# A change to a kernel

A Trainium2 kernel in Tile. Each change is traced through the code before it is run; then its result is given, and at the end why.

## The inputs

From the reference program:

~~~python
D_MODEL = 1024
BATCH = 1
SEQ = 512
DEPTH = 1
ATTN_HEADS = 8
ATTN_KV_HEADS = 2
ATTN_GROUP = ATTN_HEADS // ATTN_KV_HEADS
ATTN_HEAD_DIM = 64
ATTN_WIDTH = ATTN_HEADS * ATTN_HEAD_DIM
KV_WIDTH = ATTN_KV_HEADS * ATTN_HEAD_DIM
WINDOW = 128
ATTN_BLOCK = 128
HGRN_HEADS = 4
HGRN_DK = 128
HGRN_DV = 128
HGRN_WIDTH = HGRN_HEADS * HGRN_DK
HGRN_V_WIDTH = HGRN_HEADS * HGRN_DV
HGRN_CHUNK = 32
N_BRANCHES = 2
IN_WIDTH = ATTN_WIDTH + 2 * KV_WIDTH + 2 * HGRN_WIDTH + 2 * HGRN_V_WIDTH + N_BRANCHES * D_MODEL
PEER_HEADS = 8
PEER_N_KEYS = 128
PEER_N_EXPERTS = PEER_N_KEYS * PEER_N_KEYS
PEER_KEY_DIM = 128
PEER_TOPK = 16
PEER_TOKEN_BLOCK = 128
EPS = 1e-6
MASK_VALUE = -1e30
NSA_HEADS = 8
NSA_KV_GROUPS = 2
NSA_HPG = NSA_HEADS // NSA_KV_GROUPS
NSA_HEAD_DIM = 64
NSA_WIDTH = NSA_HEADS * NSA_HEAD_DIM
NSA_KV_WIDTH = NSA_KV_GROUPS * NSA_HEAD_DIM
CMP_BLOCK = 32
CMP_STRIDE = 16
CMP_HIDDEN = 128
SLC_BLOCK = 64
SLC_TOPK = 16
WINDOW_2 = 512
N_BRANCH = 3
MLA_HEADS = 8
def setup_inputs(seed=0):
    out = dict(first_inputs(seed))
    for name, value in second_inputs(seed + 1).items():
        if name != "x":
            out[name + "_2"] = value
    return out
def setup_inputs(seed=0):
    import zlib
    import numpy as np
    out = dict(_drawn_inputs(seed))
    spreads = {}
    factors = {'hgrn_lb_logits': 4.482,
     'hgrn_norm_g': 3.29,
     'norm_final_g': 2.875,
     'ada_b_2': 8.0,
     'norm_g_2': 8.0,
     'cmp_pos_2': 8.0,
     'cmp_k_w1_2': 6.258,
     'cmp_k_w2_2': 5.691,
     'q_norm_g_2': 8.0,
     'w_q_up_2': 2.933,
     'kv_norm_g_2': 8.0,
     'final_norm_g_2': 2.843}
    for name, (base, spread) in spreads.items():
        noise = np.random.default_rng([zlib.crc32(name.encode()), seed]).standard_normal(out[name].shape)
        drawn = base * np.exp(spread * noise) if base else spread * noise
        out[name] = __import__('jax').numpy.asarray(drawn.astype(out[name].dtype))
    for name, factor in factors.items():
        out[name] = (out[name] * factor).astype(out[name].dtype)
    return out
~~~

## The kernel

This version passes the check below. Parts that the changes do not touch are left out, as marked.

~~~python
import itertools
import math
from contextlib import ExitStack
import numpy as np
import concourse.bass as bass
import concourse.tile as tile
from concourse import mybir
from concourse._compat import with_exitstack
F32 = mybir.dt.float32
F32R = mybir.dt.float32r
BF = mybir.dt.bfloat16
I32 = mybir.dt.int32
# ... lines 13 to 17 left out
S = 512
# ... lines 19 to 25 left out
class Base:
# ... lines 27 to 31 left out
        self.flip, self.slot, self.slots = 0, -1, []
    def loads(self, ctx, bufs):
        self.wp = ctx.enter_context(self.tc.tile_pool(name="wp", bufs=bufs, reuse_waits="tile"))
    def splits(self, ctx, bufs, side=None):
        pool = ctx.enter_context(self.tc.tile_pool(name="pp", bufs=bufs, reuse_waits="tile", side=side))
# ... lines 37 to 49 left out
    def split(self, hi, lo, src, engine=None):
        self.nc.scalar.activation(hi, src, AF.Copy)
        (engine or self.nc.vector).tensor_tensor(lo, src, hi.bitcast(F32), op=OP.subtract)
# ... lines 53 to 55 left out
        raw = self.wp.tile([128, 1024], F32, name="raw")
        self.nc.sync.dma_start(raw[:, :n], src)
        return raw
    def parts(self, raw, n=1024, engine=None):
        self.slot = (self.slot + 1) % len(self.slots)
        pool = self.slots[self.slot]
        hi = pool.tile([128, 1024], F32R, name="whi")
        lo = pool.tile([128, 1024], F32R, name="wlo")
        self.split(hi[:, :n], lo[:, :n], raw[:, :n], engine)
        return hi, lo
    def stream(self, srcs, ahead):
        def steps():
            raws, at, nxt = [], 0, None
            for i in range(len(srcs) + 1):
                while at < min(len(srcs), i + ahead):
                    raws.append(self.fetch(*srcs[at]))
                    at += 1
# ... lines 73 to 116 left out
    def turn_half(self, h, y, tt, half, bank="tp"):
# ... lines 118 to 121 left out
        ks, ts = slice(half * 4, half * 4 + 4), slice(tt * 128, (tt + 1) * 128)
        p = p.rearrange("p (k t) -> p k t", k=4)
        self.split(h[0][:, ks, ts], h[1][:, ks, ts], p)
# ... lines 125 to 136 left out
HG_H, CH = 4, 32
def weave_us(main, fill):
    due = 0.0
    for us in main:
        due += us
        while due > 0:
            c = next(fill, None)
# ... lines 144 to 147 left out
def weave(main, fill, per):
    due = 0.0
    for cost in main:
        due += cost
        while due >= per:
            due -= per
            next(fill, None)
def block1(K):
    nc, tc, A = K.nc, K.tc, K.A
    x_v = A["x"].rearrange("(t p) d -> p t d", p=128)
    with ExitStack() as bctx:
# ... lines 159 to 164 left out
        with tc.manual_schedule(), tc.tile_pool(name="nrm", bufs=1, reuse_waits="tile") as T0:
# ... lines 166 to 187 left out
            rows = [K.bank() for _ in range(2)]
# ... lines 189 to 202 left out
            for tt in range(NT + 2):
# ... lines 204 to 212 left out
                if tt in (3, 4):
                    first.append(K.parts(raw.pop(0), engine=nc.gpsimd))
        P = bctx.enter_context(tc.tile_pool(name="b1", bufs=1))
# ... lines 216 to 238 left out
        def to_tok(pool, dst, p):
# ... lines 240 to 242 left out
            for tt in range(NT):
                ts = slice(tt * 128, (tt + 1) * 128)
                nc.tensor.transpose(p[:, ts], f[:, ts], K.ident)
            K.copy(dst, p.rearrange("p (a b) -> p a b", b=128))
        vh = P.tile([128, HG_H, NT, 128], F32, name="vh")
# ... lines 248 to 250 left out
        def fill_hgrn():
# ... lines 252 to 256 left out
            for hh in range(HG_H):
                to_tok(P, vh[:, hh], col_f())
                yield
            for hh in range(HG_H):
                K.copy(hgs[:, hh], col_f())
                yield
        actx = ExitStack()
        Q = actx.enter_context(tc.tile_pool(name="attn", bufs=1, reuse_waits="tile"))
        qT = Q.tile([128, 4, S], F32, name="qT")
        kT = Q.tile([128, S], F32, name="kT")
        av = Q.tile([128, NT, 128], F32, name="av")
        K.copy(kT, col_f())
        to_tok(P, av, col_f())
        for j in range(4):
            K.copy(qT[:, j], col_f())
        ya = [P.tile([128, 4, S], F32R, name="y_hi"), P.tile([128, 4, S], F32R, name="y_lo")]
        negm = P.tile([128, NT, 8], F32, name="negm")
        sums = P.tile([128, NT, 8], F32, name="sums")
        yo = Q.tile([128, NT, 512], F32, name="yo")
        class Pair:
            def __init__(self, tt, j, o):
                self.tt, self.j, self.o = tt, j, o
                self.k0 = max(tt - 1, 0)
                self.n = (tt + 1 - self.k0) * 128
                self.heads = [(i, j + 4 * i, slice(i * 64, (i + 1) * 64)) for i in range(2)]
            def scores(self):
                tt, n = self.tt, self.n
                sc = [K.bank("sc")[:, :n] for _ in range(2)]
                for i, hh, ps_ in self.heads:
                    nc.tensor.matmul(sc[i], qT[ps_, self.j, tt * 128:(tt + 1) * 128],
                                     kT[ps_, self.k0 * 128:(tt + 1) * 128], start=True, stop=False)
                for i, hh, ps_ in self.heads:
                    nc.tensor.matmul(sc[i], K.identb, abias[:, hh, 256 - n:], start=False, stop=True)
                m = Q.tile([128, 2], F32, name="sm_m", bufs=3)
                for i, hh, ps_ in self.heads:
                    nc.vector.tensor_reduce(m[:, i:i + 1], sc[i], axis=AX.X, op=OP.max)
                    nc.vector.tensor_scalar(m[:, i:i + 1], m[:, i:i + 1], 0.125, sinks[:, hh:hh + 1], op0=OP.mult, op1=OP.max)
                    nc.vector.tensor_scalar(negm[:, tt, hh:hh + 1], m[:, i:i + 1], -1.0, None, op0=OP.mult)
                self.p = [Q.tile([128, 256], F32, name="sm_p", bufs=2) for _ in range(2)]
                for i, hh, ps_ in self.heads:
                    nc.scalar.activation(self.p[i][:, :n], sc[i], AF.Exp, bias=negm[:, tt, hh:hh + 1], scale=0.125,
                                         accum_out=sums[:, tt, hh:hh + 1])
            def turn(self):
                self.pt = []
                for p in self.p:
                    tp = K.bank("tp")
                    for c in range(0, self.n, 128):
                        nc.tensor.transpose(tp[:, c:c + 128], p[:, c:c + 128], K.ident)
                    self.pt.append(Q.tile([128, 256], F32, name="sm_pt", bufs=4))
                    K.copy(self.pt[-1][:, :self.n], tp[:, :self.n])
            def values(self):
                for i, hh, ps_ in self.heads:
                    for c in range(self.n // 128):
                        nc.tensor.matmul(self.o[:, (2 * self.j + i) * 64:(2 * self.j + i + 1) * 64],
                                         self.pt[i][:, c * 128:(c + 1) * 128], av[:, self.k0 + c, ps_],
                                         start=c == 0, stop=(c + 1) * 128 == self.n)
                if self.j == 3:
                    finish(self.tt, self.o)
        def finish(tt, o):
            es = Q.tile([128, 8], F32, name="es", bufs=2)
            nc.vector.tensor_tensor(es, negm[:, tt], sinks, op=OP.add)
            nc.scalar.activation(es, es, AF.Exp)
            nc.vector.tensor_tensor(es, es, sums[:, tt], op=OP.add)
            nc.vector.reciprocal(es, es)
            nc.vector.tensor_tensor(yo[:, tt].rearrange("p (j g d) -> p g j d", g=2, d=64),
                                    o.rearrange("p (j g d) -> p g j d", g=2, d=64),
                                    es.rearrange("p (g j) -> p g j", g=2)[:, :, :, None].to_broadcast([128, 2, 4, 64]),
                                    op=OP.mult)
        def attention():
            last = None
            for tt in range(NT):
                o = K.bank("o")
                for j in range(4):
                    u = Pair(tt, j, o)
                    u.scores()
                    yield 2.0
                    u.turn()
                    if last:
                        last.values()
                    last = u
            last.values()
            for j in range(4):
                p = K.bank("tp")
                for tt in range(NT):
# ... lines 341 to 349 stand in the diff
        def fill_gates():
            ada = modulation(K, P, csil)
            for c in range(KT):
                K.copy(ga[:, c], col_f())
                yield
                next(ada)
            nc.scalar.activation(ga, ga, AF.Sigmoid)
            for c2 in range(4):
                w = K.granule(WP[c2])
                for cc in range(2):
                    c = c2 * 2 + cc
                    p = K.proj_f(w, ya, 4, cc * 512)
                    nc.vector.tensor_tensor(ga[:, c], ga[:, c], p, op=OP.mult)
                yield
                next(ada)
            for c in range(KT):
                K.copy(gh[:, c], col_f())
                yield
                next(ada)
            for _ in ada:
                pass
        hctx = ExitStack()
        T = hctx.enter_context(tc.tile_pool(name="hgrn", bufs=1, reuse_waits="tile"))
        NC = S // CH
        cmask = T.tile([128, 128], I32, name="bmask")
        nc.vector.memset(cmask, 0)
        for j in range(4):
            js = slice(j * CH, (j + 1) * CH)
            nc.vector.tensor_scalar(cmask[js, js], K.jp[js, js], 0.0, None, op0=OP.is_ge)
        scm = T.tile([128, NC, CH], F32, name="scm")
        nc.vector.memset(scm, 1.0)
        nc.vector.memset(scm[:, :, 0:1], 0.0)
        at = T.tile([128, NT, 128], F32, name="at")
        nc.vector.memset(at, 0.0)
        lf = T.tile([128, HG_H, S], F32, name="lf")
        nc.scalar.activation(lf, qh, AF.Sigmoid)
        nc.vector.tensor_tensor(qh, qh, lf, op=OP.mult)
        nc.scalar.activation(lf, hgs, AF.Sigmoid)
        nc.vector.tensor_tensor(hgs, hgs, lf, op=OP.mult)
        nc.scalar.activation(lf, kh, AF.Sigmoid)
        for hh in range(HG_H):
            nc.vector.tensor_scalar(lf[:, hh], lf[:, hh], omlb[:, hh:hh + 1], lb[:, hh:hh + 1],
                                    op0=OP.mult, op1=OP.add)
            nc.vector.tensor_scalar(kh[:, hh], lf[:, hh], -1.0, 1.0, op0=OP.mult, op1=OP.add)
        nc.scalar.activation(lf, lf, AF.Ln)
        def hgrn(yh):
            for hh in range(HG_H):
                b = T.tile([128, S], F32, name="b")
                nc.vector.tensor_tensor_scan(b, scm.rearrange("p a b -> p (a b)"), lf[:, hh], 0.0,
                                             op0=OP.mult, op1=OP.add)
                b3 = b.rearrange("p (c t) -> p c t", t=CH)
                blast = b3[:, :, CH - 1:CH]
                e = T.tile([128, S], F32, name="e", bufs=2)
                qd = T.tile([128, S], F32, name="qd")
                nc.scalar.activation(e, b, AF.Exp)
                nc.vector.tensor_tensor(qd, qh[:, hh], e, op=OP.mult)
                e = T.tile([128, S], F32, name="e", bufs=2)
                ki = T.tile([128, S], F32, name="ki")
                nc.scalar.activation(e, b, AF.Exp, scale=-1.0)
                nc.vector.tensor_tensor(ki, kh[:, hh], e, op=OP.mult)
                dec = T.tile([128, NC], F32, name="dec")
                nc.scalar.activation(dec, blast.rearrange("p c t -> p (c t)"), AF.Exp)
                e = T.tile([128, S], F32, name="e", bufs=2)
                nc.vector.tensor_tensor(e.rearrange("p (c t) -> p c t", t=CH), blast.to_broadcast([128, NC, CH]),
                                        b3, op=OP.subtract)
                nc.scalar.activation(e, e, AF.Exp)
                ke = T.tile([128, S], F32, name="ke")
                nc.vector.tensor_tensor(ke, kh[:, hh], e, op=OP.mult)
                yield 1.0
                p = K.bank("sc")
                for tt in range(NT):
                    ts = slice(tt * 128, (tt + 1) * 128)
                    nc.tensor.matmul(p[:, ts], ki[:, ts], qd[:, ts], start=True, stop=True)
                nc.vector.copy_predicated(at, cmask[:, None, :].to_broadcast([128, NT, 128]),
                                          p.rearrange("p (a b) -> p a b", b=128))
                p = K.bank("tp")
                for tt in range(NT):
                    ts = slice(tt * 128, (tt + 1) * 128)
                    nc.tensor.transpose(p[:, ts], ke[:, ts], K.ident)
                keT = T.tile([128, NT, 128], F32, name="keT")
                K.copy(keT.rearrange("p a b -> p (a b)"), p)
                yield 1.0
                st = T.tile([128, NC, 128], F32, name="st")
                nc.gpsimd.memset(st[:, 0], 0.0)
                ds = [K.bank("sc" if j < 2 else "tp") for j in range(4)]
                for c in range(NC - 1):
                    tt, j = divmod(c, 4)
                    js = slice(j * CH, (j + 1) * CH)
                    nc.tensor.matmul(ds[j][:, tt * 128:(tt + 1) * 128], keT[js, tt], vh[js, hh, tt], start=True, stop=True)
                for tt in range(NT):
                    for j in range(4):
                        c, cs = tt * 4 + j, slice(tt * 128, (tt + 1) * 128)
                        if c == 0:
                            nc.vector.tensor_copy(st[:, 1], ds[j][:, cs])
# ... lines 444 to 458 stand in the diff
                hss = T.tile([128, NT], F32, name="hss")
                nc.vector.tensor_reduce(hss, sq, axis=AX.X, op=OP.add)
                hr = T.tile([128, NT], F32, name="hr")
# ... lines 462 to 467 stand in the diff
                f = T.tile([128, S], F32, name="yf", tag="e", bufs=2)
                nc.vector.scalar_tensor_tensor(f, p, gh_col, hgs[:, hh], op0=OP.mult, op1=OP.mult)
                K.split(yh[0][:, hh], yh[1][:, hh], f)
# ... lines 471 to 479 stand in the diff
            w = K.granule(WP[4 + c2])
            for cc in range(2):
                c = c2 * 2 + cc
                p = K.proj_f(w, yh, 4, cc * 512)
                nc.vector.tensor_tensor(gh[:, c], gh[:, c], p, op=OP.mult)
                nc.gpsimd.tensor_tensor(gh[:, c], gh[:, c], ga[:, c], op=OP.add)
                K.split(mh[0][:, c], mh[1][:, c], gh[:, c])
        w_out = [K.granule(A["w_out"][g]) for g in range(2)]
        hctx.close()
    return mh, w_out
PH, PK, TOPK = 8, 128, 16
LENS = [TOPK // (i + 1) for i in range(TOPK)]
OFFS = [sum(LENS[:i]) for i in range(TOPK)]
NCAND = sum(LENS)
ND = 3
NDT = ND * 128
AHEAD = 42
USTEP = (1, 3, 5)
OHL = 2
FS = 4
FC = 26
FU = 40
PER_B, PER_C = (1.0, 1.5)
TAIL = 14
RATE = 2.7
GB = 4
UF, VF = 2, 2
OT = 8
GT = 32
GA = 4
SCRATCH = {"modrows": (3, D), "gates": (NDT // (GT), 128, PK, GT), "x1_spill": (S, D)}
def top16(K, pool, work, n, tag):
    nc = K.nc
    rest = [pool.tile([128, n], F32, name="rest_" + tag, bufs=len(work)) for _ in work]
    for vals, idx, src in work:
        nc.vector.max(out=vals[:, 0:8], in_=src)
    for (vals, idx, src), r in zip(work, rest):
        nc.vector.match_replace(out=r, in_to_replace=vals[:, 0:8], in_values=src, imm_value=-3.0e38)
    for vals, idx, src in work:
        nc.vector.max_index(out=idx[:, 0:8], in_max=vals[:, 0:8], in_values=src)
    for (vals, idx, src), r in zip(work, rest):
        nc.vector.max(out=vals[:, 8:16], in_=r)
    for (vals, idx, src), r in zip(work, rest):
        nc.vector.max_index(out=idx[:, 8:16], in_max=vals[:, 8:16], in_values=r)
def peer(K, mh, w_out):
    with ExitStack() as ctx:
        ctx.enter_context(K.tc.manual_schedule())
        return peer_body(K, mh, w_out, ctx)
def peer_body(K, mh, w_out, ctx):
    nc, tc, A = K.nc, K.tc, K.A
    K.psum(ctx, mm=4, tp=2, o=2)
    P = ctx.enter_context(tc.tile_pool(name="peer", bufs=1))
    idx0 = P.tile([128, PH * TOPK], I32, name="idx0")
    gate0 = P.tile([128, PH * TOPK], F32, name="gate0")
    act0 = P.tile([128, PH * TOPK], F32, name="act0")
    w0 = P.tile([128, PH * TOPK], F32, name="w0")
    sctx = ctx.enter_context(ExitStack())
    h0 = P.tile([128, D], F32, name="h0")
    x1d = A["x1_spill"].rearrange("(t p) d -> p t d", p=128)
    uctx = ctx.enter_context(ExitStack())
    U = uctx.enter_context(tc.tile_pool(name="usplit", bufs=2, reuse_waits="tile", side="right"))
    acts, up = {}, {}
    act0_ = P.tile([128, NDT], F32, name="act_0")
    def u_stream():
        raw, ws = {}, {}
        def fetch(a):
            if a < PK:
                raw[a] = K.fetch(A["peer_uT"][a])
        def split(a):
            if a >= PK or a in ws:
                return
            engine = nc.gpsimd if a < FC else None
            if a < FS:
                ws[a] = [U.tile([128, 1024], F32R, name="u" + n) for n in ("hi", "lo")]
                K.split(*ws[a], raw.pop(a), engine)
            else:
                ws[a] = K.parts(raw.pop(a), engine=engine)
        for a in range(UF):
            fetch(a)
            split(a)
# ... lines 560 to 582 left out
    with ExitStack() as c0:
        R = c0.enter_context(tc.tile_pool(name="h2", bufs=1, reuse_waits="tile"))
        K.splits(c0, 6, "right")
        K.slot = 1
# ... lines 587 to 590 left out
        def out_half(p, tt, half, g):
            ts, w = slice(tt * 128, (tt + 1) * 128), w_out[half * 4 + g]
            for kk in range(2):
                k, s_ = g * 2 + kk, slice(kk * 512, (kk + 1) * 512)
                K.mm3(p, (mh[0][:, k, ts], mh[1][:, k, ts]), (w[0][:, s_], w[1][:, s_]), k == 0, k == KT - 1)
# ... lines 596 to 619 left out
        for tt in (3, 0):
# ... lines 621 to 633 left out
        for _ in range(2 * (1 + len(USTEP))):
# ... lines 635 to 637 left out
    with tc.tile_pool(name="route", bufs=1, reuse_waits="tile") as R:
# ... lines 639 to 648 left out
        If = R.tile([128, 2, PH, TOPK + 1], F32, name="If")
        nc.gpsimd.memset(If, 0.0)
        V = R.tile([128, NT, 2, PH, TOPK], F32, name="V")
        I = R.tile([128, NT, 2, PH, TOPK], U32, name="I")
# ... lines 653 to 657 left out
        for _ in range(1 + len(USTEP)):
            next(early)
        for c in range(NQ + 2):
            if c < NQ:
                pj[c] = K.proj_f(next(next_q), h)
            if 1 <= c <= NQ:
                p = K.bank("tp")
                for tt in range(NT):
                    ts = slice(tt * 128, (tt + 1) * 128)
                    nc.tensor.matmul(p[:, ts], qs[c - 1][:, ts], keys[:, c - 1], start=True, stop=True)
# ... lines 668 to 672 left out
            if c >= 2:
                hh, p_ = divmod(c - 2, 2)
# ... lines 675 to 681 left out
        slots = sctx.enter_context(tc.tile_pool(name="slots", bufs=1, reuse_waits="tile", side="right"))
# ... lines 683 to 686 left out
        RB = bctx.enter_context(tc.tile_pool(name="decode", bufs=1, reuse_waits="tile"))
        def decode(tt):
# ... lines 689 to 710 left out
            at = RB.tile(kh, BF, name="at")
            nc.vector.tensor_copy(at, pos.rearrange("p h k -> p k h"))
# ... lines 713 to 717 left out
            nc.vector.tensor_tensor(ge, at[:, None].to_broadcast(shk), row_at, op=OP.is_ge)
# ... lines 719 to 733 left out
            nc.vector.tensor_tensor(at, at, oi, op=OP.subtract)
# ... lines 735 to 741 left out
            nc.vector.tensor_tensor(ge, at[:, None].to_broadcast(shk), rank_at, op=OP.is_ge)
# ... lines 743 to 774 left out
        for tt in range(NT):
            weave(decode(tt), early, PER_B)
# ... lines 777 to 779 left out
    def gate_build(G):
# ... lines 781 to 802 left out
        st = None
        for ch in range(nch):
            if ch + OHL < nch:
                onehots(ch + OHL)
            s_, o_ = divmod(ch, per)
            if o_ == 0:
                st = G.tile([128, PK, GT], F32, name="gst", bufs=1) if s_ % 2 else \
                    K.xp.tile([128, PK, GT], F32, name="gst", tag="x1")
            B, Ag = hots.pop(ch)
            for t4 in range(0, OT, 4):
# ... lines 813 to 818 left out
                nc.scalar.activation(st[:, :, t0:t0 + 4].rearrange("p a t -> p t a"),
                                     p.rearrange("p (t a) -> p t a", t=4), AF.Copy)
                yield 1.0
            if o_ == per - 1:
                for a in range(0, PK, PK // 2):
                    nc.scalar.dma_start(gd[s_][:, a:a + PK // 2], st[:, a:a + PK // 2])
    with tc.tile_pool(name="gbuild", bufs=1, reuse_waits="tile") as G:
        weave(gate_build(G), early, PER_C)
    for _ in early:
        pass
# ... lines 829 to 866 left out
    def first_tile():
        rows = [E.tile([128, D], F32, name="gath", bufs=GB) for _ in range(3)]
        rows_2(K, rows)
        nc.sync.dma_start(x[0], x1d[:, 0])
        for _ in gs:
            pass
# ... lines 873 to 877 left out
        yield from norms_2(K, x[0], rows, E.tile([128, D], F32, name="gath", bufs=GB), junk, h2, 0, "o")
# ... lines 879 to 883 left out
    vacc = [[K.bank("mm") if d < 2 else K.bank("tp") for _ in range(2)] for d in range(ND)]
    vraw, vw, wp = {}, {}, {}
# ... lines 886 to 893 left out
    for a in range(-1, PK):
# ... lines 895 to 916 left out
        for d in range(ND):
            ts = slice(d * 128, (d + 1) * 128)
            for half in range(2):
                cs = slice(half * 512, (half + 1) * 512)
                K.mm3(vacc[d][half], (wh[:, ts], wl[:, ts]), (w[0][:, cs], w[1][:, cs]), a == 0, a == PK - 1)
# ... lines 922 to 931 left out
    for _ in first:
        pass
    for tt in (2, 3):
# ... lines 935 to 1040 left out
def block2(K, x, h, wq, out):
    nc, tc, A = K.nc, K.tc, K.A
    with ExitStack() as ctx:
        K.psum(ctx, mm=2, sc=2, tp=2, o=2)
        P = ctx.enter_context(tc.tile_pool(name="b2", bufs=1, reuse_waits="tile"))
# ... lines 1046 to 1050 left out
        for tt in range(NT):
# ... lines 1052 to 1060 left out
        def proj_tile(ws, kper, cols, tt, a=h, nk=KT):
            p = K.bank()
            ts = slice(tt * 128, (tt + 1) * 128)
            for k in range(nk):
                w, s_ = ws[k // kper], slice(k % kper * cols, (k % kper + 1) * cols)
                K.mm3(p[:, :cols], (a[0][:, k, ts], a[1][:, k, ts]), (w[0][:, s_], w[1][:, s_]), k == 0, k == nk - 1)
            return p
        with ExitStack() as c1:
            K.splits(c1, 6, "right")
            with tc.tile_pool(name="b2p", bufs=1, reuse_waits="tile", side="right") as T:
                rows = T.tile([128, 3, D], F32, name="rows")
                rows_2(K, [rows[:, i] for i in range(3)])
                def norm_tile(tt):
                    y = T.tile([128, D], F32, name="y", bufs=2)
                    junk = T.tile([128, D], BF, name="sqj")
                    for _ in norms_2(K, x[tt], [rows[:, i] for i in range(3)], y, junk, h, tt, "tp"):
                        pass
# ... lines 1078 to 1085 left out
                def heads_n(tt):
                    flat = qk.pop(tt).rearrange("p a b -> p (a b)")
                    ts = slice(tt * 128, (tt + 1) * 128)
                    for dst, c0, n in ((qn, 0, 4), (kn, 512, 2)):
# ... lines 1090 to 1094 left out
                        if n == 4:
                            nc.scalar.activation(dst[:, :, ts], p, AF.Copy, scale=0.125)
                        else:
                            nc.vector.tensor_copy(dst[:, :, ts], p)
# ... lines 1099 to 1202 left out
        def key_units(tt):
            ts = slice(tt * 128, (tt + 1) * 128)
            for br in range(2):
                o = shared_bank()
                for hh in range(NSA_H):
                    j, g = hh % 4, hh // 4
                    gs = slice(g * 64, (g + 1) * 64)
                    u = Unit(tt, qn[gs, j, ts], kn[gs, br, :(tt + 1) * 128], sums[:, tt, 1 + br, hh:hh + 1],
# ... lines 1211 to 1223 left out
        def mla_units(tt):
            ts = slice(tt * 128, (tt + 1) * 128)
# ... lines 1226 to 1234 left out
            for hh in range(MLA_H):
                u = Unit(tt, qF[:, hh, ts], kF[:, hh, :(tt + 1) * 128], ms[:, hh:hh + 1],
# ... lines 1237 to 1248 left out
        def attention():
            line, after = [None] * (LAG + LAGV + 1), None
            for u in itertools.chain(units(), (None,) * (LAG + LAGV + 2)):
                if isinstance(u, float):
                    yield u
                    continue
                while u and u.needs and u.needs not in done:
                    yield 1.0
                if u:
                    u.scores()
                yield u.us if u else 0.5
                if after:
                    while "z" not in done:
                        yield 1.0
                    after()
                    after = None
                line = [u] + line[:LAG + LAGV]
                if line[LAG]:
                    line[LAG].turn()
                if line[LAG + LAGV]:
                    line[LAG + LAGV].values()
                    after = line[LAG + LAGV].post and line[LAG + LAGV].post()
        def mix(tt, o, k0):
# ... lines 1272 to 1274 left out
            ks, ts = slice(k0, k0 + 4), slice(tt * 128, (tt + 1) * 128)
            mt = late["T"].tile([128, 4, 128], F32, name="mt", bufs=2)
            nc.vector.tensor_tensor(mt, p.rearrange("p (j t) -> p j t", j=4), late["z"][k0 // 4][:, :, ts], op=OP.mult)
            m = late["m"]
            K.split(m[0][:, ks, ts], m[1][:, ks, ts], mt)
# ... lines 1280 to 1334 left out
        def blocks():
            with tc.tile_pool(name="cmp", bufs=1, reuse_waits="tile", side="right") as T:
# ... lines 1337 to 1398 left out
        def heads(T):
# ... lines 1400 to 1420 left out
            for tt in range(NT):
                ts = slice(tt * 128, (tt + 1) * 128)
                p, pv = K.bank(), K.bank()
                for o, cs in ((p, slice(0, 512)), (pv, slice(512, 1024))):
                    K.mm3(o, (lat[0][:, 2, ts], lat[1][:, 2, ts]), (w[0][:, cs], w[1][:, cs]), True, True)
# ... lines 1426 to 1452 left out
        def out_tiles(tts):
            for half in range(2):
                cs = slice(half * 512, (half + 1) * 512)
                def product(tt, p, w, g):
                    ts = slice(tt * 128, (tt + 1) * 128)
                    for kk in range(2):
                        k, s_ = g * 2 + kk, slice(kk * 512, (kk + 1) * 512)
                        K.mm3(p, (late["m"][0][:, k, ts], late["m"][1][:, k, ts]), (w[0][:, s_], w[1][:, s_]),
# ... lines 1461 to 1488 left out
        def fill():
            with ExitStack() as r:
                R = r.enter_context(tc.tile_pool(name="mla", bufs=1, reuse_waits="tile", side="right"))
                with tc.tile_pool(name="sqs", bufs=1, reuse_waits="tile", side="right") as tmp:
# ... lines 1493 to 1518 left out
        f = fill()
        weave_us(attention(), f)
        for _ in f:
            pass
        actx.close()
        K.splits(ctx, 2)
        for i, _ in enumerate(out_tiles((2, 3))):
# ... lines 1526 to 1617 left out
~~~

## The check

Each version is built for the chip and then run in the instruction-level simulator with its race detector on. The run must end, and the outputs must be finite and agree with the reference within bounds. A version can fail by a data race, a semaphore race, a deadlock, NaN or inf, wrong values, a read of memory that it has not written, or a refusal by the build. The simulator fills memory that was never written with NaN and refuses most reads of bytes that still belong to an earlier tile. Tile gives a tile its slot at its first write; tiles of one tag take their slots in the order in which the code first writes them, while other ready work may be reordered; a deadlock over slots is found when the kernel is built. The race detector takes semaphore waits and drains, with what follows from them, as order. Queue order serves between TensorE's matmuls and transposes, except in the row-tile case below; on another engine it does not order a compute instruction's write after an earlier compute instruction's read, whatever the distance. It also counts as data races, when nothing orders them, two engines on one PSUM bank and 32-partition quadrant, reads included; two matmuls from different row tiles of one tiling mode into one bank and quadrant; and two Pool instructions in which different Q7 cores both read or both write the same 16 partitions, the cores being counted from each operand's start partition. A wait on an engine's compute instruction covers its earlier compute instructions. Most reads of SBUF or PSUM bytes last written under another tensor's name are refused, padding included.

## Change 1, to the kernel above

~~~diff
--- before.py
+++ after.py
@@ -341,9 +341,10 @@
                     nc.tensor.transpose(p[:, tt * 128:(tt + 1) * 128], yo[:, tt, j * 128:(j + 1) * 128], K.ident)
                 K.split(ya[0][:, j], ya[1][:, j], p)
         fill = fill_hgrn()
-        weave(attention(), fill, 2.0)
-        for _ in fill:
-            pass
+        if True:
+            weave(attention(), fill, 2.0)
+            for _ in fill:
+                pass
         actx.close()
         gh = K.xp.tile([128, KT, S], F32, name="gh", tag="x1")
         WP = A["w_proj"]
@@ -444,15 +445,14 @@
                         elif c + 1 < NC:
                             nc.vector.scalar_tensor_tensor(st[:, c + 1], st[:, c], dec[:, c:c + 1], ds[j][:, cs],
                                                            op0=OP.mult, op1=OP.add)
-                    yield 0.5
+                yield 1.0
                 o = K.bank("o")
                 for tt in range(NT):
-                    ts = slice(tt * 128, (tt + 1) * 128)
-                    nc.tensor.matmul(o[:, ts], at[:, tt], vh[:, hh, tt], start=True, stop=False)
-                    for j in range(4):
-                        c = tt * 4 + j
-                        nc.tensor.matmul(o[j * 32:(j + 1) * 32, ts], qd[:, c * CH:(c + 1) * CH], st[:, c],
-                                         start=False, stop=True, tile_position=(0, j * 32))
+                    nc.tensor.matmul(o[:, tt * 128:(tt + 1) * 128], at[:, tt], vh[:, hh, tt], start=tt == 0, stop=False)
+                for c in range(NC):
+                    tt, j = divmod(c, 4)
+                    nc.tensor.matmul(o[j * 32:(j + 1) * 32, tt * 128:(tt + 1) * 128], qd[:, c * CH:(c + 1) * CH], st[:, c],
+                                     start=False, stop=c >= NC - 4, tile_position=(0, j * 32))
                 o3 = o.rearrange("p (t v) -> p t v", v=128)
                 sq = T.tile([128, NT, 128], F32, name="sq", tag="e", bufs=2)
                 nc.scalar.activation(sq.rearrange("p a b -> p (a b)"), o, AF.Square)
@@ -462,6 +462,7 @@
                 K.rsqrt_mean(hr, hss, 128)
                 y = T.tile([128, NT, 128], F32, name="y", tag="ki")
                 nc.vector.tensor_tensor(y, o3, hr[:, :, None].to_broadcast([128, NT, 128]), op=OP.mult)
+                yield 1.0
                 p = K.bank("tp")
                 for tt in range(NT):
                     nc.tensor.transpose(p[:, tt * 128:(tt + 1) * 128], y[:, tt], K.ident)
@@ -471,9 +472,10 @@
                 yield 1.0
         yh = [T.tile([128, 4, S], F32R, name="yh_hi"), P.tile([128, 4, S], F32R, name="yh_lo", tag="y_lo")]
         fill = fill_gates()
-        weave(hgrn(yh), fill, 1.0)
-        for _ in fill:
-            pass
+        with tc.manual_schedule(engines={nc.tensor.engine}):
+            weave(hgrn(yh), fill, 1.0)
+            for _ in fill:
+                pass
         nc.scalar.activation(gh, gh, AF.Sigmoid)
         mh = [K.hp.tile([128, KT, S], F32R, name="hT_hi"), K.hp.tile([128, KT, S], F32R, name="hT_lo")]
         for c2 in range(4):
~~~

### Trace

1. Hunks in order.
 - Hunk 1 wraps `weave(attention(), fill, 2.0)` and its drain loop in `if True:`.
 - Hunk 2 replaces the four `yield 0.5` inside `for tt` by one `yield 1.0` after the loop. It also regroups the matmuls into `o = K.bank("o")`: first the four `at` products with `start=tt == 0`, then sixteen `qd`/`st` products with `stop=c >= NC - 4`.
 - Hunk 3 adds `yield 1.0` after `y` (tag `ki`) and before `p = K.bank("tp")`.
 - Hunk 4 puts the second weave and its drain under `tc.manual_schedule(engines={nc.tensor.engine})`. This touches the TensorE order of `hgrn` and `fill_gates`, hence the tags `e`, `ki`, `y_lo` and the banks.

2. Hunk 1: `if True:` runs the same three statements once. Nothing is altered.

3. Hunk 2, the written-bits. At tt=0, `start=True` clears the bits of the whole bank on all four quadrants and writes columns 0:128. At tt=1, columns 128:256 have clear bits, so `start=False` overwrites; tt=2 and tt=3 do likewise. All 512 columns now have their bits set.
 At c=0, partitions 0:32 and columns 0:128 are added to. At c=7 (tt=1, j=3), partitions 96:128 and columns 128:256 are added to; at c=15, partitions 96:128 and columns 384:512. The Trainium skill's PSUM page gives this as a working idiom: the first-flag only on the first matmul in the bank, with disjoint columns after it. It also says that the last-flag has no effect, so `stop=c >= NC - 4` changes no sums.

4. Could the 32-column products be row tiles that clash? `qd[:, c*CH:(c+1)*CH]` and `st[:, c]` span 128 partitions, and `tile_position=(0, j * 32)` keeps row 0 and varies only the column. The outputs start at partition 0, 32, 64 or 96, matching the column. They are column tiles of one row tile, row 0, so nothing collides.

5. Banks across yields. `ds` takes two `sc` and two `tp` banks. Its last read, in the `st` recurrence, now comes before the new `yield 1.0`, so no bank is held there. At hunk 3's yield, `o` has had its last read in the line that makes `y`, and `tp` is taken afterwards. The new yields hold fewer banks than the old ones did.

6. Yield count. Before: 1.0 + 1.0 + 4×0.5 + 1.0 = 5.0 per head. After: five yields of 1.0 (after `ke`, after `keT`, after the recurrence, after `y`, and at the end). With `per` = 1.0, each yield calls `next(fill)` exactly once, so code order can be numbered by yields 1 to 20.

7. What `fill_gates` does per call. Calls 1 to 8 copy `ga[:, c]` for c=0..7. Call 9 does the Sigmoid and c2=0, with `p = K.proj_f(w, ya, 4, cc * 512)`. Calls 10, 11 and 12 do c2=1, 2 and 3. The last read of `ya` in code is therefore in call 12, at yield 12. That is head 2 after `keT`: head 0 has yields 1–5, head 1 has 6–10, and head 2 begins with 11 and 12.

8. Who else needs the bytes of `ya[1]`? `ya` holds `P.tile([128, 4, S], F32R, name="y_lo")`, and `yh` holds `P.tile([128, 4, S], F32R, name="yh_lo", tag="y_lo")`. `P` was opened with `bufs=1`, so both tiles have one slot.
 The first write of `yh[1]` is `K.split(yh[0][:, hh], yh[1][:, hh], f)` in head 0, between yields 4 and 5. That stands in code well before call 12. So the subtract of head 0 cannot be issued until the projections of call 12 have read `ya[1]`.

9. Was that a cycle before the change? With TensorE free to reorder, the projections of calls 9 to 12 could be scheduled while the subtract waited for its slot. They do not depend on `hgrn` data: their inputs are `ya` and the weights `w`. The old version therefore had a way out. Under hunk 4 the question becomes whether TensorE, in code order, can reach call 12 with the subtracts of heads 0 and 1 still unissued.

10. The tag `e`, `bufs=2`. In each head it holds three `e` tiles, `sq`, and `f` (name `yf`, `tag="e"`). `f` is read by both halves of `K.split`: the Copy, and the subtract `tensor_tensor(lo, src, hi.bitcast(F32), op=OP.subtract)`. The subtract is the blocked one, so `f` keeps its slot.
 - Head 0: `f` holds one slot, called A.
 - Head 1: the three `e` tiles and `sq` can pass one after another through slot B, each released by its reader (`qd`, `ki`, `ke`, the `hss` reduction). Then `f` of head 1 takes B, and its subtract also writes `yh[1]` and is blocked.
 - Head 2: the first `e` needs a slot for `nc.scalar.activation(e, b, AF.Exp)`. A and B are both held by the two `f` tiles.
 If slots instead had to alternate strictly, the second `e` of head 1 would already be stuck; the result is no better.

11. TensorE in code order through this stretch. Calls 9 and 10 (yields 9 and 10) run c2=0 and c2=1. At yield 11 call 11 runs c2=2; it needs nothing from head 2. Next in code is head 2's `nc.tensor.matmul(p[:, ts], ki[:, ts], qd[:, ts], ...)`. It reads `qd` and `ki` of head 2, which are products with `e` tiles that have no slot. TensorE stops there. The c2=3 projections of call 12 stand behind it, after the `ke` transposes.

12. The cycle, closed: head 2's score matmul waits for `qd`, which waits for an `e` slot. The slot waits for the release of `f` of head 0 or 1, whose subtract waits for the `y_lo` slot. That slot waits for call 12's `proj_f(w, ya, ...)`, which stands behind the score matmul in TensorE's fixed order. Reordering on VectorE or ScalarE does not help, because none of those engines' ready work frees A, B or `y_lo`.

13. Does an unseen line decide this? The body of `manual_schedule` is left out. The argument `engines={nc.tensor.engine}` names TensorE, and the reading used is that its instructions keep code order. `proj_f` is also left out, but it takes `ya` as its operand, and its four-step contraction over the split pair reads `ya[1]`. The slot sharing and the call numbers are printed.

14. Weighing. The regrouped accumulation, the tiles and the banks all close. The fixed TensorE order turns an early first write of `yh_lo` into a cycle over the `y_lo` and `e` slots. It holds on every schedule of the other engines and is met when the kernel is built, before any value is computed. The forecast is a deadlock.

Verdict before the run: it deadlocks (chance of passing: 7 in 100).

### Result

The version deadlocked.

~~~text
DeadlockException: Deadlock detected!
Tile yh_lo_1588 (needed by I-1848, InstTensorTensor from kernel.py::52) is waiting for a slot of tag 'y_lo' of pool 'b1' (bufs=1); all of that tag's slots are held by y_lo_476.
Tile b_2469 (needed by I-2470, InstTensorScalarPtr from kernel.py::399) is waiting for a slot of tag 'b' (without tag= or offset=, a tile's tag is its name) of pool 'hgrn' (bufs=1); all of that tag's slots are held by b_2177.
Tile st_2569 (needed by I-2570, InstMemset from kernel.py::434) is waiting for a slot of tag 'st' (without tag= or offset=, a tile's tag is its name) of pool 'hgrn' (bufs=1); all of that tag's slots are held by st_2281.
Tile e_2179 (needed by I-2181, InstActivation from kernel.py::405) is waiting for a slot of tag 'e' (without tag= or offset=, a tile's tag is its name) of pool 'hgrn' (bufs=2); all of that tag's slots are held by yf_1845, yf_2136.
Tile whi_2395 (needed by I-2397, InstActivation from kernel.py::51) is waiting for a slot of tag 'whi' (without tag= or offset=, a tile's tag is its name) of pool 'pp' (bufs=2); all of that tag's slots are held by whi_2249, whi_2322.
Tile raw_2605 (needed by I-2606, InstDMACopy from kernel.py::57) is waiting for a slot of tag 'raw' (without tag= or offset=, a tile's tag is its name) of pool 'wp' (bufs=4); all of that tag's slots are held by raw_2393, raw_2437, raw_2489, raw_2537.
If the tiles on a line above must be live at the same time, raise bufs= for their tag or give some of them another tag.
  line 1616, in kernel: with tile.TileContext(nc) as tc:
~~~

## Why change 1 failed

Another version passed the same check. Against the failing version:

~~~diff
--- before.py
+++ after.py
@@ -341,7 +341,7 @@
                     nc.tensor.transpose(p[:, tt * 128:(tt + 1) * 128], yo[:, tt, j * 128:(j + 1) * 128], K.ident)
                 K.split(ya[0][:, j], ya[1][:, j], p)
         fill = fill_hgrn()
-        if True:
+        with tc.manual_schedule(engines={nc.tensor.engine}):
             weave(attention(), fill, 2.0)
             for _ in fill:
                 pass
@@ -472,7 +472,7 @@
                 yield 1.0
         yh = [T.tile([128, 4, S], F32R, name="yh_hi"), P.tile([128, 4, S], F32R, name="yh_lo", tag="y_lo")]
         fill = fill_gates()
-        with tc.manual_schedule(engines={nc.tensor.engine}):
+        if True:
             weave(hgrn(yh), fill, 1.0)
             for _ in fill:
                 pass
~~~

The message starts with `yh_lo_1588` waiting for `y_lo_476`. `yh[1]` uses `tag="y_lo"` in pool `b1` with one slot, which `ya[1]` holds until its last read, the c2=3 `K.proj_f(w, ya, 4, cc * 512)` in `fill_gates`, resumption 12. Code order puts that after head 2's score matmuls and `ke` transposes. So the subtracts of `K.split(yh[0][:, hh], yh[1][:, hh], f)` in heads 0 and 1 stay blocked, and their `f` tiles, `yf_1845` and `yf_2136`, keep both slots of `e`. Head 2's first `e_2179` gets none, so `qd` and `ki` are never made. `tc.manual_schedule(engines={nc.tensor.engine})` holds TensorE at the score matmul, ahead of the projections that would free `y_lo`. The cycle closes; the `b`, `st`, `whi` and `raw` waits are likely its backlog.

The deciding rule, slot release by the last reader plus fixed TensorE order, follows from the code and the message; the body of `manual_schedule` is not printed.

The repair's `if True:` around `weave(hgrn(yh), fill, 1.0)` cures it: the same tags and slots remain, but TensorE may run the `ya` projections, which need nothing from `hgrn`, before head 2's scores. That free order is what protects the same lines in the passing kernel.

On a chip. The build stops while the instructions are being ordered, so no program exists and nothing reaches a chip.

The trace in hindsight. Steps 8 to 12 decided it, and the message names their links: `y_lo` held by `y_lo_476`, `e` held by two `yf` tiles, and an activation whose `e` tile is waiting for a slot. The recount agrees: five resumptions per head, eight for the `ga` copies, then 9 to 12 for c2=0 to 3, so the last `ya` read falls at yield 12, in head 2. The result settles step 10's doubt on slot alternation: head 1 did get through to `yf_2136`, and head 2's first `e` stuck. Step 13 rests on the unseen bodies of `manual_schedule` and `proj_f`, and step 9 on free reordering; the passing version bears both out. The regrouped accumulation of step 3 also stands in the passing version. No second fault was named.

To carry over. When a change fixes one engine's order around two interleaved generators, number their resumptions and check, for every shared tag, that the old tile's last read on that engine does not stand behind work that needs the new tile's first write, including through other tags that the blocked instruction keeps occupied.
